# A change to a kernel

A Trainium2 kernel in raw Bass. Each change is traced through the code before it is run; then its result is given, and at the end why.

## The inputs

From the reference program:

~~~python
D_MODEL = 1024
BATCH = 1
SEQ = 512
DEPTH = 1
D_HEAD = 64
NSA_HEADS = 8
NSA_KV_HEADS = 2
NSA_GROUP = NSA_HEADS // NSA_KV_HEADS
D_NSA = NSA_HEADS * D_HEAD
D_KV = NSA_KV_HEADS * D_HEAD
N_BRANCH = 3
N_GATES = NSA_HEADS * N_BRANCH
CMP_BLOCK = 32
CMP_STRIDE = 16
CMP_HIDDEN = 256
SEL_BLOCK = 64
SEL_TOPK = 16
WINDOW = 512
Q_BLOCK = 64
GMLP_GROUPS = 8
GMLP_GROUP_DIM = 64
D_GMLP = GMLP_GROUPS * GMLP_GROUP_DIM
CHUNK = 128
D_MIX = D_NSA + D_GMLP
D_PROJ = D_NSA + 6 * D_KV + N_GATES + 2 * D_GMLP
SPLITS = (D_NSA, D_NSA + D_KV, D_NSA + 2 * D_KV, D_NSA + 3 * D_KV, D_NSA + 4 * D_KV, D_NSA + 5 * D_KV, D_NSA + 6 * D_KV, D_NSA + 6 * D_KV + N_GATES)
REL_BUCKETS = 32
REL_MAX_DIST = 128
D_FF = 2816
CONV_WIDTH = 3
EPS = 1e-6
NEG_INF = -1e30
FORCED_SCORE = 1e4
_first_inputs = first_inputs
_narrow_inputs = first_inputs
DEPTH_2 = 2
CHUNK_2 = 64
Q_BLOCK_2 = 128
ROPE_THETA = 10000.0
RMS_EPS = 1e-6
A_HEADS = D_MODEL // 128
A_HEAD_DIM = 64
IDX_HEADS = 8
def setup_inputs(seed=0):
    out = dict(first_inputs(seed))
    for name, value in second_inputs(seed + 1).items():
        if name != "x":
            out[name + "_2"] = value
    for name, value in third_inputs(seed + 2).items():
        if name != "x":
            out[name + "_3"] = value
    return out
def setup_inputs(seed=0):
    import zlib
    import numpy as np
    out = dict(_drawn_inputs(seed))
    spreads = {}
    factors = {'cmp_b1_k': 3.767, 'k_norm_cmp': 2.838}
    for name, (base, spread) in spreads.items():
        noise = np.random.default_rng([zlib.crc32(name.encode()), seed]).standard_normal(out[name].shape)
        drawn = base * np.exp(spread * noise) if base else spread * noise
        out[name] = jnp.asarray(drawn.astype(out[name].dtype))
    for name, factor in factors.items():
        out[name] = (out[name] * factor).astype(out[name].dtype)
    return out
~~~

## The kernel

This version passes the check below. Parts that the changes do not touch are left out, as marked.

~~~python
import math
from contextlib import ExitStack, contextmanager
import numpy as np
import concourse.bass as bass
from concourse import mybir
from concourse.alu_op_type import AluOpType as ALU
F32 = mybir.dt.float32
ACT = mybir.ActivationFunctionType
AX_X = mybir.AxisListType.X
P = 128
T = 512
TT = T // P
D = 1024
KD = D // P
BANK = 512
BANKS = 8
D_FF = 2816
KF = D_FF // P
CONV_K = 4
# ... lines 20 to 23 left out
UNIT = 2048
# ... lines 25 to 49 left out
        self.s_hi = over("s_hi", WORK_AT + SOURCE_AT, 2, 2, T)
        self.s_lo = over("s_lo", WORK_AT + SOURCE_AT + 4 * T, 2, 2, T)
# ... lines 52 to 62 left out
        tensor, first = next((r, a) for r, a, end in self.regions if a <= at and at + n <= end)
# ... lines 64 to 81 left out
    def bank(self, b):
        return self.psum[:, b, :]
@contextmanager
def stage(nc, *names, starts={}, from_one=()):
    mark = nc.get_next_instruction_name()
    sems = [nc.alloc_semaphore(f"{n}_{mark}") for n in names]
# ... lines 88 to 94 left out
class Count:
    def __init__(self, engine, sem, base=0):
        self.engine, self.sem, self.base, self.n = engine, sem, base, 0
# ... lines 98 to 105 left out
def hold(engine, sem, value):
    engine.wait_ge(sem, value)
    engine.nop(nofuse=True)
def pairs(n):
    return n // 2, n % 2
UNIT_SEMS = ("loaded0", "loaded1", "rounded0", "rounded1", "split0", "split1", "used0", "used1")
UNIT_STARTS = {"split0": 1, "split1": 1, "used0": 1, "used1": 1}
def load_unit(core, sp, sems, c, half, a, src):
    loaded, split = sems[0:2], sems[4:6]
    hold(sp, split[half], c + 1)
    sp.dma_start(core.raw(half, a)[:, :, 0:src.shape[2]], src).then_inc(loaded[half], 16)
def round_unit(core, act, sems, c, half, per, a=1, n=UNIT):
    loaded, rounded, used = sems[0:2], sems[2:4], sems[6:8]
# ... lines 119 to 122 left out
def rest_unit(core, dve, sems, c, half, a=1, n=UNIT):
    rounded, split = sems[2:4], sems[4:6]
# ... lines 125 to 128 left out
def load_following(core, sp, sems, following, done):
    for half, (a, src) in enumerate(following or ()):
        load_unit(core, sp, sems, done[half], half, a, src)
    for half in range(2 if following else 0):
        sp.wait_ge(sems[half], 16 * done[half] + 16)
def round_following(core, act, sems, following, done, per):
    if following:
        a, src = following[0]
        round_unit(core, act, sems, done, 0, per, a, src.shape[2])
def rest_following(core, dve, sems, following, done):
    if following:
        a, src = following[0]
        rest_unit(core, dve, sems, done, 0, a, src.shape[2])
def first_columns(weight, cols):
    return [(KD // 2, weight(half * KD // 2, 0, min(cols, BANK))) for half in range(2)]
def first_rows(weight):
    return [(2, weight(2 * half)) for half in range(2)]
LOADED, SPLIT, FIRST_SPLIT = 1, 2, 3
def prepared_starts(prepared):
    starts = dict(UNIT_STARTS)
    if prepared:
        starts.update(loaded0=16, loaded1=16)
    if prepared == SPLIT:
        starts.update(rounded0=1, split0=2)
    return starts
def walk_loads(sp, n, load, prepared):
# ... lines 155 to 158 left out
def unsplit(c, prepared):
    return range(1 if isinstance(c, int) and c == 0 and prepared == SPLIT else 0, 2)
def walk(engine, n, visit, ahead=None, first=None):
    if ahead and first is None:
        ahead(0)
    first = first or 0
# ... lines 165 to 175 left out
def three_passes(nc, bank, left, right, start, stop):
    (l_hi, l_lo), (r_hi, r_lo) = left, right
    nc.tensor.matmul(bank, l_hi, r_hi, start=start, stop=False)
    nc.tensor.matmul(bank, l_hi, r_lo, start=False, stop=False)
    return nc.tensor.matmul(bank, l_lo, r_hi, start=False, stop=stop)
def seen(core, half, a, k, lo, hi):
    b = UNIT // a
    return [w[:, half, k * b + lo:k * b + hi] for w in (core.w_hi, core.w_lo)]
def rows_product(core, src, tiles, weight, finish, prepared=0, following=None, loads=(), add=None):
    nc = core.nc
    units = tiles // 2
    chunks = -(-units // 2)
    assert units % 2 == 0 or following is None
    def halves(c):
        return range(1 if isinstance(c, int) and 2 * c + 1 == units else 2)
    with stage(nc, *UNIT_SEMS, "source_rounded", "banks_full", "finished", "extra_in", "added",
               starts={**prepared_starts(prepared), "split0": 1}) as (block, *sems):
        used = sems[6:8]
        source_rounded, banks_full, finished, extra_in, added = sems[8:13]
        by_pool = KD // 4 + 1
        @block.sync
        def _(sp):
            def load(c, j):
                for half in halves(c):
                    load_unit(core, sp, sems, c, half, 2, weight(4 * c + 2 * half))
            walk_loads(sp, chunks, load, prepared)
            for dst, view in loads:
                sp.dma_start(dst, view).then_inc(extra_in, 16)
            load_following(core, sp, sems, following, (chunks, chunks))
        @block.gpsimd
        def _(pool):
            for m in range(by_pool if add else 0):
                pool.wait_ge(finished, m + 1)
                add(nc.gpsimd, m).then_inc(added, 1)
        @block.tensor
        def _(pe):
            def multiply(c, j):
                for half in halves(c):
                    last = isinstance(c, int) and 2 * c + half == units - 1
                    pe.wait_ge(sems[4 + half], c + 2)
                    for a in range(2):
                        for m in range(KD):
                            mm = three_passes(nc, core.bank(m), seen(core, half, 2, a, m * P, (m + 1) * P),
                                              (core.s_hi[:, half, a, :], core.s_lo[:, half, a, :]),
                                              start=(isinstance(c, int) and c + half + a == 0), stop=(last and a == 1))
                            if last and a == 1:
                                mm.then_inc(banks_full, 1)
                    if not last:
                        mm.then_inc(used[half], 1)
            multiply(0, 0)
            if chunks > 2:
                with pe.Fori(1, chunks - 1) as c:
                    multiply(c, 0)
            multiply(chunks - 1, 0)
        @block.scalar
        def _(act):
            def split(c, j):
                for half in halves(c):
                    hold(act, used[half], c + 1)
                    nc.scalar.activation(core.s_hi[:, half, :, :], src[:, bass.ds(4 * c + 2 * half, 2), :],
                                         ACT.Copy).then_inc(source_rounded, 1)
                    if half in unsplit(c, prepared):
                        round_unit(core, act, sems, c, half, 1)
            split(0, 0)
            walk(act, chunks - 1, lambda c, j: split(c + 1, j))
            round_following(core, act, sems, following, chunks, 1)
        @block.vector
        def _(dve):
            def split(c, j):
                for half in halves(c):
                    dve.wait_ge(source_rounded, 2 * c + half + 1)
                    source_rest = nc.vector.tensor_tensor(
                        core.s_lo[:, half, :, :], src[:, bass.ds(4 * c + 2 * half, 2), :],
                        core.s_hi[:, half, :, :].bitcast(F32), ALU.subtract)
                    if half in unsplit(c, prepared):
                        rest_unit(core, dve, sems, c, half)
                    else:
                        source_rest.then_inc(sems[4], 1)
            split(0, 0)
            walk(dve, chunks - 1, lambda c, j: split(c + 1, j))
            rest_following(core, dve, sems, following, chunks)
            if loads:
                dve.wait_ge(extra_in, 16 * len(loads))
            for m in range(KD):
                dve.wait_ge(banks_full, m + 1)
                finish(m).then_inc(finished, 1)
            for m in range(by_pool if add else KD, KD):
                dve.wait_ge(finished, m + 1)
                add(nc.vector, m).then_inc(added, 1)
DH = 64
LAYERS_2 = 2
A_HEADS, IDX_HEADS, IDX_DIM, B_HEADS = 8, 8, 32, 4
D_A = A_HEADS * DH
D_B = B_HEADS * 2 * DH
TOPK = min(256, T // 4)
QA_AT, KA_AT, VA_AT = 0, D_A, 2 * D_A
# ... lines 272 to 281 left out
CT = CHUNK_COLS // P
class Ring:
    SEMS = ("loaded0", "loaded1", "rounded0", "rounded1", "split0", "split1", "used0", "used1")
    STARTS = {"split0": 1, "split1": 1, "used0": 1, "used1": 1}
    def __init__(self, core, sems, ready=0, turn=0):
        self.core = core
        self.loaded, self.rounded, self.split, self.used = sems[0:2], sems[2:4], sems[4:6], sems[6:8]
        self.units, self.uses, self.turn, self.ready = [0, 0], [0, 0], turn, ready
    def take(self, counts, uses):
        return Units(self, counts, uses)
class Units:
    def __init__(self, ring, counts, uses):
        self.ring, self.core = ring, ring.core
        self.slots = [(ring.turn + half) % 2 for half in range(2)]
# ... lines 296 to 298 left out
        for half, s in enumerate(self.slots):
            ring.units[s] += counts[half]
            ring.uses[s] += uses[half]
        ring.turn = (ring.turn + sum(counts)) % 2
    def load(self, sp, c, half, a, src):
        s, r = self.slots[half], self.ring
        hold(sp, r.split[s], self.at[half] + c + 1)
        sp.dma_start(self.core.raw(s, a)[:, :, 0:src.shape[2]], src).then_inc(r.loaded[s], 16)
    def round(self, act, c, half, per, a=1, n=UNIT):
# ... lines 308 to 312 left out
    def rest(self, dve, c, half, a=1, n=UNIT):
# ... lines 314 to 321 left out
    def wait_split(self, pe, c, half):
        pe.wait_ge(self.ring.split[self.slots[half]], self.at[half] + c + 2)
    def wait_used(self, engine, half, n):
        engine.wait_ge(self.ring.used[self.slots[half]], self.used_at[half] + n + 1)
    def seen(self, half, a, k, lo, hi):
        return seen(self.core, self.slots[half], a, k, lo, hi)
    def used(self, ins, half):
        ins.then_inc(self.ring.used[self.slots[half]], 1)
class Rows:
    SEMS = ("source_rounded",)
    FIRST = (4, 5, 6, 7, 0, 1, 2, 3)
    def __init__(self, ring, src, tiles, weight, sems, source_ready=None, banks_free=None, order=FIRST):
        self.core, self.src, self.weight, self.order = ring.core, src, weight, order
        self.n = tiles // 2
        self.odd = self.n % 2
        last = (self.n - 1) % 2
        counts = (self.n - self.n // 2, self.n // 2)
        self.units = ring.take(counts, [counts[h] + (KD - 1 if h == last else 0) for h in range(2)])
        self.last = (self.n - 1) // 2, last
        (self.source_rounded,) = sems
        self.source_ready, self.banks_free = source_ready, banks_free
    def halves(self, c):
        return range(1 if isinstance(c, int) and 2 * c + 1 == self.n else 2)
    def walk(self, engine, visit, first):
# ... lines 346 to 352 left out
    def load(self, sp):
# ... lines 354 to 359 left out
    def multiply(self, pe):
        core, units = self.core, self.units
# ... lines 362 to 394 left out
        rest = self.source_rest(dve, 0, 0)
# ... lines 396 to 415 left out
    def wait_bank(self, engine, m):
        c, half = self.last
        self.units.wait_used(engine, half, c + m + 1)
class Turn:
    SEMS = ("turned", "stored_act", "stored_dve")
    def __init__(self, core, jobs, others, ident, sems):
        self.core, self.jobs, self.ident, self.others = core, list(others) + list(jobs), ident, len(others)
        self.turned, self.stored_act, self.stored_dve = sems
        self.soon = self.others + 2
    def bank(self, n):
        return self.core.bank(Rows.FIRST[n % BANKS])
    def wait_stored(self, engine, n):
        engine.wait_ge((self.stored_act, self.stored_dve)[n % 2], n // 2 + 1)
    def source_ready(self, engine, tiles):
        for n in range(self.others + tiles - 2, self.others + tiles):
            self.wait_stored(engine, n)
# ... lines 432 to 437 left out
        for n, (sources, dst, scale) in enumerate(self.jobs):
# ... lines 439 to 447 left out
        sources, dst, scale = self.jobs[n]
# ... lines 449 to 462 left out
class GatedSum:
    SEMS = ("summands_in", "scaled", "added_pool", "added_dve", "source_rested")
    def __init__(self, core, rows, merged, gate, loads, sems):
        self.core, self.rows, self.merged, self.gate, self.loads = core, rows, merged, gate, loads
        self.summands_in, self.scaled, self.added_pool, self.added_dve, self.source_rested = sems
    def load(self, sp):
        for dst, view in self.loads:
            sp.dma_start(dst, view).then_inc(self.summands_in, 16)
    def source_ready(self, engine, tiles):
        engine.wait_ge(self.added_pool, tiles // 2)
        engine.wait_ge(self.added_dve, tiles // 2)
# ... lines 474 to 477 left out
    def add(self, engine, m):
        return engine.tensor_tensor(self.merged[:, m, :], self.merged[:, m, :], self.gate[:, m, :], ALU.add)
# ... lines 480 to 500 left out
    SEMS = ("first_loaded", "first_rounded")
    PIECES = 4
    def __init__(self, core, slot, units, free_after, round_at, rest_at):
        self.core, self.slot, self.units, self.free_after = core, slot, units, free_after
        self.round_at, self.rest_at = round_at, rest_at
# ... lines 506 to 510 left out
        for slot, view in self.units:
# ... lines 512 to 532 left out
    SEMS = ("residual", "gained", "rested", "squared", "summed", "sum_ready", "mean_ready", "root_ready", "inverted")
    def __init__(self, core, ones, rows, gain, by_token, sems):
        self.core, self.ones, self.rows, self.gain, self.by_token = core, ones, rows, gain, by_token is not None
# ... lines 536 to 540 left out
    def add(self, dve, m):
        self.rows.wait_bank(dve, m)
        x = self.core.x[:, m, :]
        self.core.nc.vector.tensor_tensor(x, x, self.core.bank(m), ALU.add).then_inc(self.residual, 1)
# ... lines 545 to 605 left out
    SEMS = ("scaled", "silus", "made", "biased", "convolved", "conv_steps")
    STARTS = {"made": CT + 1}
    def __init__(self, ring, norm, gate_w, up_w, hidden, conv, sems):
        self.core, self.norm, self.weights, self.hidden = ring.core, norm, (gate_w, up_w), hidden
        self.taps, self.width, self.bias = conv if conv else (None, 0, None)
        self.conv = conv
        self.units = ring.take((FF_CHUNKS,) * 2, (CT * FF_CHUNKS,) * 2)
# ... lines 613 to 619 left out
    def bank(self, j, half, m):
        return self.core.bank(4 * j + CT * half + m)
    def passes(self, j, half, m, k):
        core = self.core
        return three_passes(core.nc, self.bank(j, half, m), self.units.seen(half, KD, k, m * P, (m + 1) * P),
                            (core.h_hi[:, k, :], core.h_lo[:, k, :]), start=(k == 0), stop=(k == KD - 1))
    def multiply(self, pe):
        norm, units = self.norm, self.units
# ... lines 628 to 651 left out
        walk(pe, FF_CHUNKS, visit, first=1)
# ... lines 653 to 675 left out
        nc, scratch, width, units = self.core.nc, self.scratch, self.width, self.units
# ... lines 677 to 713 left out
        units, norm = self.units, self.norm
# ... lines 715 to 728 left out
        units, norm = self.units, self.norm
# ... lines 730 to 755 left out
    SEMS = ("stored",)
    def __init__(self, ring, norm, weight, dst, sems):
        self.core, self.norm, self.weight, self.dst = ring.core, norm, weight, dst
        n = len(CHUNKS_2)
        self.units = ring.take((n, n), (n, 4 * n))
        (self.stored,) = sems
# ... lines 762 to 766 left out
    def bank(self, c, m):
        return self.core.bank((4 * c + m) % TILE_BANKS)[:, 0:CHUNKS_2[c][1]]
    def passes(self, c, half, m, k):
        core, n = self.core, CHUNKS_2[c][1]
# ... lines 771 to 774 left out
        norm, units = self.norm, self.units
# ... lines 776 to 817 left out
        to, bank = self.dst[:, m, at:at + n], self.bank(c, m)
        for first, heads, width in ((VA_AT, A_HEADS, DH), (VB_AT, B_HEADS, 2 * DH)):
# ... lines 820 to 822 left out
        self.core.nc.scalar.activation(to, bank, ACT.Copy, scale=self.norm.stat[:, m:m + 1]).then_inc(self.stored, 1)
# ... lines 824 to 850 left out
    SEMS = ("flipped", "rounded", "rested", "doubled", "dotted", "relued", "weighed", "scaled", "masked", "picked", "dve_steps", "pool_steps")
    STARTS = {"picked": 3}
    JOBS = [(t, h) for t in range(1, TT) for h in range(IDX_HEADS)]
# ... lines 854 to 858 left out
        self.core, self.picker, self.pr, self.stored, self.rope = core, picker, pr, stored, rope
        self.chunk_mask, self.ident = chunk_mask, ident
# ... lines 861 to 869 left out
        first = self.PER_HALF * self.SCORING.index(s) + (0, 2, 4, 5)[m]
# ... lines 871 to 877 left out
        core, nc = self.core, self.core.nc
# ... lines 879 to 899 left out
        core, nc = self.core, self.core.nc
# ... lines 901 to 939 left out
        acc, weight, relu = picker.row(t, 0)[:, 0:nk], picker.iw[:, t, h:h + 1], self.relu[:, n % 4, 0:nk]
# ... lines 941 to 962 left out
    SEMS = ("gain_in", "residual", "squared", "turned", "total", "mean_ready", "root_ready", "inverted", "made_dve", "scaled",
            "made_pool", "written")
    BY_ACT = (1, 4, 6)
    def __init__(self, core, ident, ones, rows, gain, out, sems):
        self.core, self.ident, self.ones, self.rows, self.gain, self.out = core, ident, ones, rows, gain, out
# ... lines 968 to 973 left out
    def bank(self, n):
        return self.core.bank(n if n < BANKS - 1 else 0)
# ... lines 976 to 981 left out
    def load(self, sp):
        sp.dma_start(self.gain_row, self.gain.partition_broadcast(P)).then_inc(self.gain_in, 16)
    def wait_made(self, engine, n):
        by_act = sum(m in self.BY_ACT for m in range(n + 1))
# ... lines 986 to 1002 left out
        nc, last = self.core.nc, self.core.bank(BANKS - 1)
# ... lines 1004 to 1057 left out
def dense_chain(core, ones, src, out_w, gain, gate, up, down, conv=None, after=None, final=None, prepared=LOADED, turn=None, gated_sum=None):
# ... lines 1059 to 1072 left out
    starts.update(ring_loaded0=16, ring_loaded1=0 if prepared == FIRST_SPLIT else 16, ring_rounded0=int(prepared >= SPLIT))
    with stage(nc, *names, starts=starts) as (block, *all_sems):
        named = dict(zip(names, all_sems))
        own = lambda part, sems: [named[f"{part}_{n}"] for n in sems]
        ring = Ring(core, own("ring", Ring.SEMS), ready=prepared)
# ... lines 1078 to 1173 left out
def flip(core, jobs, ident, following=None, loaded=False, writes=()):
# ... lines 1175 to 1178 left out
        stored = [stored_act, stored_dve]
# ... lines 1180 to 1208 left out
        def _(act):
            if loaded:
                round_following(core, act, sems, following, 0, 1)
            store(act, 0, lambda to, what, scale: nc.scalar.activation(to, what, ACT.Copy, scale=scale))
# ... lines 1213 to 1273 left out
    def by_dve(n):
        return not meanwhile and n % TT == TT - 1
# ... lines 1276 to 1410 left out
    def by_dve(n):
        return n >= dve_from and n % TT == TT - 1
# ... lines 1413 to 1468 left out
        def _(pool):
            beside.on_pool(pool)
# ... lines 1471 to 1827 left out
        def _(pool):
            nc.gpsimd.memset(scores, NEG).then_inc(cleared, 1)
# ... lines 1830 to 1927 left out
    def load(self, sp, s):
        if s >= self.loaded_ahead:
            c, half = divmod(s, 2)
            self.units.load(sp, c, half, KD // 2, self.plan[c][1](half * KD // 2))
    def round(self, act, s):
        if s < self.steps:
            self.units.round(act, s // 2, s % 2, (1, 4)[s % 2], KD // 2, BANK)
    def rest(self, dve, s):
        if s < self.steps:
            self.units.rest(dve, s // 2, s % 2, KD // 2, BANK)
    def bank(self, n):
        return self.core.bank(n % self.banks)
# ... lines 1940 to 2149 left out
    def round(self, act, k):
        act.wait_ge(self.whole, k + 1)
        self.core.nc.scalar.activation(self.core.h_hi[:, k, :], self.full[:, k, :], ACT.Copy).then_inc(self.rounded, 1)
# ... lines 2153 to 2187 left out
    def rest(self, dve, k):
        dve.wait_ge(self.rounded, k + 1)
        self.core.nc.vector.tensor_tensor(self.core.h_lo[:, k, :], self.full[:, k, :], self.core.h_hi[:, k, :].bitcast(F32),
                                          ALU.subtract).then_inc(self.rested, 1)
# ... lines 2192 to 2203 left out
    def __init__(self, ring, plan, pr, sems):
        Columns.__init__(self, ring, plan, (None, None, 0), BANKS - RIDER_BANKS, None, sems)
        self.pr = pr
    def width(self, c):
        return min(BANK, D_PROJ - c * BANK)
    def round(self, act, s):
        if s < self.steps:
            self.units.round(act, s // 2, s % 2, (1, 4)[s % 2], KD // 2, self.width(s // 2))
    def rest(self, dve, s):
        if s < self.steps:
            self.units.rest(dve, s // 2, s % 2, KD // 2, self.width(s // 2))
# ... lines 2215 to 2261 left out
        def _(pool):
            nc.gpsimd.memset(rider.table[REL_BUCKETS:REL_BUCKETS + 1, :], NEG).then_inc(rider.table_ready, 1)
# ... lines 2264 to 2396 left out
    def __init__(self, pr, tables, scratch):
        self.pr, (self.cos64, self.sin64, self.cos32, self.sin32) = pr, tables
        self.tmp = scratch
# ... lines 2400 to 2434 left out
    def __init__(self, core, picker, picks, chunk_mask, loads, ones):
        self.core, self.picker, self.picks, self.chunk_mask, self.loads = core, picker, picks, chunk_mask, loads
        self.ones = ones
# ... lines 2438 to 2611 left out
S_HEADS, S_GROUPS, S_STATE = 16, 2, 128
S_INNER = S_HEADS * DH
G_HEADS, G_DIM = 8, 128
Z_COL = 0
XBC_COL = Z_COL + S_INNER
XBC = S_INNER + 2 * S_GROUPS * S_STATE
DT_COL = XBC_COL + XBC
# ... lines 2619 to 2627 left out
SMALL_COLS = BETA_ROW + G_HEADS
# ... lines 2629 to 2633 left out
        def _(pool):
            out, a, b = jobs[-1]
            nc.gpsimd.tensor_tensor(out, a, b, ALU.mult).then_inc(multiplied, 1)
        @block.vector
        def _(dve):
            for out, a, b in jobs[:-1]:
                nc.vector.tensor_tensor(out, a, b, ALU.mult).then_inc(multiplied, 1)
class States:
    SEMS = ("small_cleared", "small_in", "residual_saved", "small_rounded", "small_split", "made", "emptied_act", "emptied_dve", "decay_steps", "ready",
# ... lines 2643 to 2693 left out
    def by_act(self, kind, which):
        return kind in ("turn_b", "turn_rows", "turn_x") or kind == "turn_y" and (which < 4 or which % 2 == 0)
    def by_dve(self, kind, which):
        return not self.by_act(kind, which)
# ... lines 2698 to 2706 left out
    def wait_made(self, engine, kind, which):
        engine.wait_ge(self.made, self.index[kind, which] + 1)
    def bank(self, kind, which):
        return self.core.bank(BANKS - RIDER_BANKS + self.index[kind, which] % RIDER_BANKS)
# ... lines 2711 to 2736 left out
    def on_tensor(self, pe, s, m):
        for slot, kind, which in self.at(s, m):
            self.job(pe, kind, which)
    def job(self, pe, kind, which):
# ... lines 2741 to 2791 left out
        else:
            g = which // 4
            pe.wait_ge(self.scaled_act, TT + 2 * g)
            if g:
                pe.wait_ge(self.scaled_dve, 2)
# ... lines 2797 to 2804 stand in the diff
        for t in range(TT):
            i = slice(t * P, (t + 1) * P)
# ... lines 2807 to 2810 left out
    def keep_x(self, act, t, g):
        self.wait_made(act, "turn_x", (t, g))
        self.core.nc.scalar.copy(self.xs[:, t, g * 4 * P:(g + 1) * 4 * P], self.bank("turn_x", (t, g))
                                 ).then_inc(self.emptied_act, 1)
    def keep_y(self, act, k):
        self.wait_made(act, "turn_y", k)
        self.core.nc.scalar.activation(self.y_T[:, k, :], self.bank("turn_y", k), ACT.Copy, scale=self.norm_cols[:, k:k + 1]
                                       ).then_inc(self.emptied_act, 1)
    def scale_y(self, act, t, g):
        y = self.xs[:, t, g * 4 * P:(g + 1) * 4 * P]
        n = g * TT + t
        self.core.nc.scalar.activation(y, y, ACT.Copy, scale=self.ms[:, 2, n:n + 1]).then_inc(self.scaled_act, 1)
# ... lines 2823 to 2827 left out
    def on_scalar(self, act, s):
# ... lines 2829 to 2843 left out
        if s == 5:
# ... lines 2845 to 2851 left out
            nc.scalar.copy(flat(self.beta_tok), bank[:, at:at + TT * G_HEADS]).then_inc(self.emptied_act, 1)
# ... lines 2853 to 2869 left out
                self.scale_y(act, t, 0)
    def between(self, act, c, m):
# ... lines 2872 to 2883 stand in the diff
            self.steps = Count(dve, self.decay_steps)
            dve.wait_ge(self.small_rounded, 1)
            nc.vector.tensor_tensor(self.small_lo, self.small_w.rearrange("p k n -> p (k n)"), self.small_hi.bitcast(F32),
                                    ALU.subtract).then_inc(self.small_split, 1)
# ... lines 2888 to 2891 left out
        if s == 6:
            self.wait_made(dve, "last", 0)
            nc.vector.tensor_copy(self.last.rearrange("p t h -> p (t h)"), self.bank("last", 0)[:, 0:TT * ROWS]
                                  ).then_inc(self.emptied_dve, 1)
# ... lines 2896 to 3028 left out
    def end_vector(self, dve):
        nc = self.core.nc
        for t in range(1, TT):
            y, z = self.y_and_z(t, 1)
            self.wait_kept(dve, "past", (1, t))
            nc.vector.tensor_tensor(y, y, self.past[:, t - 1, :], ALU.add).then_inc(self.added, 1)
        for t in (2, 3):
            y, z = self.y_and_z(t, 1)
            dve.wait_ge(self.added, t)
            dve.wait_ge(self.columns.stored, 20)
            nc.vector.tensor_tensor(y, y, z, ALU.mult).then_inc(self.added, 1)
        dve.wait_ge(self.added, 5)
# ... lines 3041 to 3055 stand in the diff
        self.wait_kept(pool, "head", self.PER_GROUP - 1)
        for t in range(1, TT):
            y, z = self.y_and_z(t, 0)
            self.wait_kept(pool, "past", (0, t))
            nc.gpsimd.tensor_tensor(y, y, self.past[:, t - 1, :], ALU.add).then_inc(self.pool_steps, 1)
        pool.wait_ge(self.columns.stored, 16)
# ... lines 3062 to 3067 left out
        pool.wait_ge(self.columns.stored, 20)
        for t in range(2):
            y, z = self.y_and_z(t, 1)
# ... lines 3071 to 3076 stand in the diff
    def __init__(self, core, ident, ones, rows, first, second, words, sems):
        self.core, self.ident, self.ones, self.rows, self.first, self.second = core, ident, ones, rows, first, second
        self.pair = words[:, 0:2 * KD].rearrange("p (k c) -> p k c", c=2)
        self.both = words[:, 2 * KD:3 * KD]
        self.warm = words[:, 3 * KD:3 * KD + 1]
# ... lines 3082 to 3089 left out
    def prepare(self, dve):
# ... lines 3091 to 3093 left out
        v.tensor_tensor(self.both, self.first, self.second, ALU.mult).then_inc(self.paired, 1)
    def add(self, dve, m):
        self.rows.wait_bank(dve, m)
        x = self.core.x[:, m, :]
        self.core.nc.vector.tensor_tensor(x, x, self.core.bank(m), ALU.add).then_inc(self.residual, 1)
# ... lines 3099 to 3150 left out
    def round(self, act, k):
        act.wait_ge(self.whole, k + 1)
        self.core.nc.scalar.activation(self.core.h_hi[:, k, :], self.full[:, k, :], ACT.Copy).then_inc(self.rounded, 1)
    def rest(self, dve, k):
        dve.wait_ge(self.rounded, k + 1)
        self.core.nc.vector.tensor_tensor(self.core.h_lo[:, k, :], self.full[:, k, :], self.core.h_hi[:, k, :].bitcast(F32),
                                          ALU.subtract).then_inc(self.rested, 1)
    def finish(self, dve, k):
        x = self.core.x[:, k, :]
        if k == 0:
            dve.wait_ge(self.spread, 2)
        self.core.nc.vector.scalar_tensor_tensor(out=x, in0=x, scalar=self.first[:, k:k + 1], in1=self.core.bank(7),
# ... lines 3163 to 3174 stand in the diff
    with stage(nc, *names, starts=starts) as (block, *all_sems):
        named = dict(zip(names, all_sems))
        own = lambda part, sems: [named[f"{part}_{n}"] for n in sems]
        ring = Ring(core, own("ring", Ring.SEMS), ready=FIRST_SPLIT, turn=1)
        turned = Turn(core, *turn, own("turn", Turn.SEMS))
        rows_out = Rows(ring, src, KD, out_w, own("out", Rows.SEMS), turned.source_ready, turned.banks_free)
        norm = Norm(core, ones, rows_out, gain, None, own("norm", Norm.SEMS))
        gated = Gated(ring, norm, gate, up, hidden, None, own("gated", Gated.SEMS))
        rows_down = Rows(ring, hidden, KF, down, own("down", Rows.SEMS), gated.hidden_ready, gated.banks_free)
# ... lines 3184 to 3189 stand in the diff
            rows_out.load(sp)
            rider.load_small(sp)
            gated.load(sp)
            rows_down.load(sp)
# ... lines 3194 to 3199 stand in the diff
                follow.wait_loaded(sp, 0, half)
        @block.tensor
        def _(pe):
            turned.on_tensor(pe)
            rows_out.multiply(pe)
            gated.multiply(pe)
            rows_down.multiply(pe)
            norms.total_up(pe)
            norms.spread_out(pe)
# ... lines 3209 to 3215 stand in the diff
        @block.scalar
        def _(act):
# ... lines 3218 to 3228 left out
            for k in range(KD):
                norms.round(act, k)
                if k == KD // 2 - 1:
                    columns.round(act, 1)
# ... lines 3233 to 3245 stand in the diff
            rows_out.rest_first(dve)
            turned.on_vector(dve, False)
# ... lines 3248 to 3265 left out
            for k in range(KD):
                norms.finish(dve, k)
            for s in range(1, columns.steps):
# ... lines 3269 to 3279 stand in the diff
            "turned_stored", "rows_in0", "rows_in1", "rows_in2", "keys_scaled", "products", "differences",
            "decay_ready", "decay_kept", "exp_ready", "used", "lasts", "queries_scaled")
# ... lines 3282 to 3285 left out
    def __init__(self, core, columns, ident, keep, qkv, k_tok, v_tok, couple_T, attn_T, sums_tok, last_sum,
                 last_decay, merged, hot, drams, sems):
# ... lines 3288 to 3332 left out
    def on_tensor(self, pe, s, m):
# ... lines 3334 to 3474 left out
        def _(pe):
            for s in range(columns.steps):
                columns.multiply(pe, s, rider)
        @block.gpsimd
        def _(pool):
            rider.on_pool(pool)
# ... lines 3481 to 3816 left out
class Third:
    KX, KQ = XBC // P, QKV // P
    def __init__(self, core, a, rows_dram, drams):
        self.core, self.rows_dram, self.drams = core, rows_dram, drams
        KX, KQ = self.KX, self.KQ
# ... lines 3822 to 3837 left out
        rows = lambda v: v.rearrange("(k p) -> k p", p=P)
# ... lines 3839 to 3842 left out
        loads = ([(self.keep, a["upper"]), (self.masks, a["levels"].rearrange("l p i -> p l i")),
# ... lines 3844 to 3862 left out
    def state_parts(self, a):
        core, KX, chunk, gate = self.core, self.KX, self.chunk, self.merged
        x_T, bc = core.work(4096, KD, T), core.work(16384, 2 * S_GROUPS, T)
        z, xs, xdt = core.work(4096, TT, S_INNER), core.work(8192, TT, S_INNER), core.work(12288, TT, S_INNER)
        plan = ([(Columns.CONVOLVED, chunk(XBC_COL + S_INNER, 0), lambda m: bc[:, m, :], ACT.Silu, KD)]
# ... lines 3868 to 3871 left out
                + [(Columns.BY_FEATURE, chunk(GATE_S_COL, c), lambda m, c=c: gate[:, 4 * c + m, :], ACT.Sigmoid, None)
                   for c in range(2)])
        conv = (self.conv_s[:, 0:CONV_K * KX], self.conv_s[:, CONV_K * KX:(CONV_K + 1) * KX], KX)
        states = dict(keep=self.keep, d_skip=self.d_skip, x_T=x_T, b_T=bc[:, 0:S_GROUPS, :], small_loads=self.small_loads,
                      c_T=bc[:, S_GROUPS:2 * S_GROUPS, :], xs=xs, xdt=xdt, y_T=self.y_T, z=z, small_w=self.small_w,
# ... lines 3877 to 3883 stand in the diff
    conv_g, keep, masks, hot = third.conv_g, third.keep, third.masks, third.hot
# ... lines 3885 to 3893 stand in the diff
    couple_T, attn_T = v_T, core.work(0, G_HEADS, T)
    gate = core.work(8192, KD, T)
    gz_dram = drams["gz"].rearrange("(t p) d -> p t d", p=P)
    plan = ([(Columns.CONVOLVED, chunk(QKV_COL, c), lambda m, c=c: qkv[:, 4 * c + m, :], ACT.Silu, 4 * c)
# ... lines 3898 to 3915 left out
    up = lambda k, lo, n, tiles: ffn(k, lo + D_FF, n, tiles)
# ... lines 3917 to 3919 left out
def shape_constants():
# ... lines 3921 to 3926 left out
    def tiles(m):
# ... lines 3928 to 3959 left out
def build(nc, a, bias_rows, out):
    sum_rows = nc.dram_tensor("sum_rows", (S_HEADS, T), F32).ap()
    drams = {n: nc.dram_tensor(f"kept_{n}", dims, F32).ap() for n, dims in (
# ... lines 3963 to 3970 left out
    third = Third(core, a, sum_rows, drams)
# ... lines 3972 to 3987 left out
~~~

## The check

Each version is built for the chip and then run in the instruction-level simulator with its race detector on. The run must end, and the outputs must be finite and agree with the reference within bounds. A version can fail by a data race, a semaphore race, a deadlock, NaN or inf, wrong values, a read of memory that it has not written, or a refusal by the build. The simulator fills memory that was never written with NaN and refuses most reads of bytes that still belong to an earlier tile.

## Change 1, to the kernel above

~~~diff
--- before.py
+++ after.py
@@ -2797,8 +2797,12 @@
             for t in range(TT):
                 mm = nc.tensor.transpose(bank[:, t * P:(t + 1) * P], self.xs[:, t, which * P:(which + 1) * P], self.ident)
         mm.then_inc(self.made, 1)
-    def end_tensor(self, pe):
-        self.on_tensor(pe, 14, 0)
+    def end_tensor(self, pe, k):
+        self.job(pe, "turn_y", k)
+    def source_ready(self, act, tiles):
+        act.wait_ge(self.emptied_act, sum(self.by_act(k, w) for _, k, w in self.JOBS[0:self.index["turn_y", tiles - 1] + 1]))
+        act.wait_ge(self.emptied_dve, sum(self.by_dve(k, w) for _, k, w in self.JOBS[0:self.index["turn_y", tiles - 1] + 1]))
+        self.wait_made(act, "past", (1, TT - 1))
     def clip(self, act, h):
         nc, d = self.core.nc, self.decay[:, h % self.RING, :]
         act.wait_ge(self.rows_in[h % self.RING], 16 * (h // self.RING) + 16)
@@ -2872,12 +2876,15 @@
         if c == 6 and m >= 2:
             for k in range(2 * m - 4, 2 * m - 2):
                 self.keep_y(act, k)
+            if m == 2:
+                self.first_source(act, 0)
+    def wait_bank_empty(self, pe, m):
+        n = max(n for n in range(len(self.JOBS)) if BANKS - RIDER_BANKS + n % RIDER_BANKS == m)
+        self.wait_emptied(pe, n)
     def end_scalar(self, act):
         self.take_root(act, 1)
         for t in range(2):
             self.scale_y(act, t, 1)
-        for k in (4, 6):
-            self.keep_y(act, k)
     def start(self, dve, s):
         nc = self.core.nc
         if s == 0:
@@ -3041,15 +3048,17 @@
         dve.wait_ge(self.gated, TT + 2)
         self.sum_squares(dve, 1, range(TT))
         self.mean(dve, 1)
+    def end_scales(self, dve):
+        nc = self.core.nc
         self.invert(dve, 1)
         dve.wait_ge(self.inverted, 2)
         for t in (2, 3):
             y, z = self.y_and_z(t, 1)
             nc.vector.tensor_scalar(y, y, self.ms[:, 2, TT + t:TT + t + 1], None, ALU.mult).then_inc(self.scaled_dve, 1)
-        for k in (5, 7):
-            self.wait_made(dve, "turn_y", k)
-            nc.vector.tensor_scalar(self.y_T[:, k, :], self.bank("turn_y", k), self.norm_cols[:, k:k + 1], None, ALU.mult
-                                    ).then_inc(self.emptied_dve, 1)
+    def end_keep(self, dve, k):
+        self.wait_made(dve, "turn_y", k)
+        self.core.nc.vector.tensor_scalar(self.y_T[:, k, :], self.bank("turn_y", k), self.norm_cols[:, k:k + 1], None, ALU.mult
+                                          ).then_inc(self.emptied_dve, 1)
     def on_pool(self, pool):
         nc = self.core.nc
         nc.gpsimd.memset(self.small_w, 0.0).then_inc(self.small_cleared, 1)
@@ -3071,6 +3080,60 @@
             if t:
                 pool.wait_ge(self.added, t)
             nc.gpsimd.tensor_tensor(y, y, z, ALU.mult).then_inc(self.gated, 1)
+class StatesOut:
+    SEMS = ("source_rounded", "merged")
+    FIRST, SECOND = (3, 4, 0, 1, 2), (5, 6, 7)
+    def __init__(self, ring, src, weight, merged, columns, rider, sems):
+        self.core, self.merged_to, self.columns, self.rider = ring.core, merged, columns, rider
+        self.source_rounded, self.merged = sems
+        self.rows = Rows(ring, src, KD, weight, (self.source_rounded,), source_ready=rider.source_ready)
+        self.stored = self.columns.stored
+    def load(self, sp):
+        self.rows.load(sp)
+    def passes(self, half, a, m, start=False, stop=False):
+        core, units = self.core, self.rows.units
+        return three_passes(core.nc, core.bank(m), units.seen(half, 2, a, m * P, (m + 1) * P),
+                            (core.s_hi[:, units.slots[half], a, :], core.s_lo[:, units.slots[half], a, :]),
+                            start=start, stop=stop)
+    def multiply(self, pe):
+        units, rider, entries = self.rows.units, self.rider, 4 * len(self.columns.plan)
+        for half in range(2):
+            units.wait_split(pe, 0, half)
+            for a in range(2):
+                for i, m in enumerate(self.FIRST):
+                    if half + a == 0:
+                        pe.wait_ge(self.stored, entries - len(self.FIRST) + i + 1)
+                    self.passes(half, a, m, start=(half + a == 0))
+                if half:
+                    for k in ((4, 5, 6), (7,))[a]:
+                        rider.end_tensor(pe, k)
+        for half in range(2):
+            for a in range(2):
+                for i, m in enumerate(self.SECOND):
+                    if half + a == 0:
+                        rider.wait_bank_empty(pe, m)
+                    mm = self.passes(half, a, m, start=(half + a == 0))
+            units.used(mm, half)
+        for half in range(2):
+            units.wait_split(pe, 1, half)
+            for a in range(2):
+                for m in range(KD):
+                    mm = self.passes(half, a, m, stop=(half == 1 and a == 1))
+                    if a == 1 and (half or m == KD - 1):
+                        units.used(mm, half)
+    def round_weights(self, act, n):
+        self.rows.units.round(act, n // 2, n % 2, 1)
+    def round_source(self, act, n):
+        self.rows.split_source(act, n // 2, n % 2)
+    def rest_weights(self, dve, n):
+        self.rows.units.rest(dve, n // 2, n % 2)
+    def rest_source(self, dve, n):
+        self.rows.source_rest(dve, n // 2, n % 2)
+    def merge(self, dve):
+        for m in range(KD):
+            self.rows.wait_bank(dve, m)
+            v = self.merged_to[:, m, :]
+            self.core.nc.vector.tensor_tensor(v, v, self.core.bank(m), ALU.mult).then_inc(self.merged, 1)
 class TwoNorms:
     SEMS = ("paired", "residual", "squared", "total", "mean_ready", "root_ready", "steps", "inverted", "diag_act", "diag_dve",
             "spread", "whole", "rounded", "rested", "final")
@@ -3163,12 +3226,14 @@
                                                  op0=ALU.mult, op1=ALU.mult).then_inc(self.final, 1)
     def ready(self, pe, k):
         pe.wait_ge(self.rested, k + 1)
-def chain_into_states(core, ident, ones, src, out_w, gain, gate, up, down, first, second, words, plan, conv, following, states, turn):
+def chain_into_states(core, ident, ones, src, out_w, gain, gate, up, down, first, second, words, plan, conv, product, following,
+                      states, turn):
     nc = core.nc
     hidden = core.work(0, KF, T)
     parts = [("ring", Ring.SEMS, Ring.STARTS), ("out", Rows.SEMS, {}), ("norm", Norm.SEMS, {}),
              ("gated", Gated.SEMS, Gated.STARTS), ("down", Rows.SEMS, {}), ("norms", TwoNorms.SEMS, {}),
-             ("columns", Columns.SEMS, {}), ("states", States.SEMS, {}), ("turn", Turn.SEMS, {})]
+             ("columns", Columns.SEMS, {}), ("states", States.SEMS, {}), ("turn", Turn.SEMS, {}),
+             ("product", StatesOut.SEMS, {})]
     names = [f"{part}_{n}" for part, sems, _ in parts for n in sems]
     starts = {f"{part}_{n}": v for part, _, own in parts for n, v in own.items()}
     starts.update(ring_loaded1=16, ring_rounded1=1)
@@ -3184,6 +3249,8 @@
         norms = TwoNorms(core, ident, ones, rows_down, first, second, words, own("norms", TwoNorms.SEMS))
         columns = Columns(ring, plan, conv, BANKS - RIDER_BANKS, None, own("columns", Columns.SEMS))
         rider = States(core, columns, ident, residual_final=norms.final, sems=own("states", States.SEMS), **states)
+        states_out = StatesOut(ring, *product, columns, rider, own("product", StatesOut.SEMS))
+        rider.first_source = states_out.round_source
         follow = ring.take((1, 1), (1, 1))
         @block.sync
         def _(sp):
@@ -3194,6 +3261,7 @@
             for s in range(columns.steps):
                 columns.load(sp, s)
                 rider.on_sync(sp, s)
+            states_out.load(sp)
             for half, (a, src) in enumerate(following):
                 follow.load(sp, 0, half, a, src)
             for half in range(2):
@@ -3209,7 +3277,7 @@
             columns.multiply_first(pe, rider, norms.ready)
             for s in range(1, columns.steps):
                 columns.multiply(pe, s, rider)
-            rider.end_tensor(pe)
+            states_out.multiply(pe)
         @block.gpsimd
         def _(pool):
             rider.on_pool(pool)
@@ -3233,13 +3301,21 @@
             for s in range(1, columns.steps):
                 columns.round(act, s + 1)
                 if s == columns.steps - 1:
-                    follow.round(act, 0, 0, 1)
+                    states_out.round_weights(act, 0)
                 if s % 2 == 0:
                     columns.last_silu(act, s // 2 - 1)
                 rider.on_scalar(act, s)
                 if s % 2:
                     columns.store(act, s // 2, rider)
+            states_out.round_weights(act, 1)
+            states_out.round_source(act, 1)
             rider.end_scalar(act)
+            for k in (4, 6):
+                rider.keep_y(act, k)
+            for n in (2, 3):
+                states_out.round_source(act, n)
+                states_out.round_weights(act, n)
+            follow.round(act, 0, 0, 1, KD // 2, BANK)
         @block.vector
         def _(dve):
             turned.on_vector(dve, True)
@@ -3269,11 +3345,22 @@
                 rider.start(dve, s)
                 columns.rest(dve, s + 1)
                 if s == columns.steps - 1:
-                    follow.rest(dve, 0, 0)
+                    states_out.rest_weights(dve, 0)
                 rider.on_vector(dve, s)
                 if s % 2:
                     columns.convolve(dve, s // 2)
             rider.end_vector(dve)
+            states_out.rest_source(dve, 0)
+            states_out.rest_weights(dve, 1)
+            states_out.rest_source(dve, 1)
+            rider.end_scales(dve)
+            for k in (5, 7):
+                rider.end_keep(dve, k)
+            for n in (2, 3):
+                states_out.rest_source(dve, n)
+                states_out.rest_weights(dve, n)
+            follow.rest(dve, 0, 0, KD // 2, BANK)
+            states_out.merge(dve)
 class Deltas:
     SEMS = ("merged_saved", "cleared", "hot_ready", "squared", "summed", "mean_ready",
             "root_ready", "inverted", "factors_ready", "factors_saved", "k_factors", "q_factors", "normed", "turned",
@@ -3877,7 +3964,7 @@
                       bias_col=self.bias_col, log_col=self.log_col, sums_tok=self.sums_tok, steps_tok=self.steps_tok,
                       beta_tok=self.beta_tok, norm_cols=self.cols[:, KD:2 * KD],
                       drams=(self.x_dram, self.rows_dram, self.drams["deltas"]))
-        return plan, conv, first_rows(self.w_proj_s), states
+        return plan, conv, (self.y_T, self.w_proj_s, gate), first_columns(self.section(QKV_COL), QKV), states
 def third_block(core, a, third, ident, ones, out):
     nc = core.nc
     KQ, section, chunk, drams, cols = third.KQ, third.section, third.chunk, third.drams, third.cols
@@ -3885,9 +3972,6 @@
     sums_tok, beta_tok, last_sum, last_decay = third.sums_tok, third.beta_tok, third.last_sum, third.last_decay
     w_proj_g, w_out, merged = third.w_proj_g, third.w_out, third.merged
     x_dram, merged_dram, gate_dram = third.x_dram, third.merged_dram, third.gate_dram
-    rows_product(core, third.y_T, KD, third.w_proj_s,
-                 lambda m: nc.vector.tensor_tensor(merged[:, m, :], merged[:, m, :], core.bank(m), ALU.mult),
-                 prepared=SPLIT, following=first_columns(section(QKV_COL), QKV))
     qkv = core.work(4096, KQ, T)
     q_T, k_T, v_T = (qkv[:, n * G_HEADS:(n + 1) * G_HEADS, :] for n in range(3))
     k_tok, v_tok = core.work(16384, TT, D), core.work(20480, TT, D)
~~~

### Trace

1. The diff, hunk by hunk.
- `end_tensor` runs one `turn_y` job. A new `source_ready` waits on `emptied_act`, `emptied_dve` and the `made` count of `past`.
- `between` calls `first_source(act, 0)` at c=6, m=2. `wait_bank_empty` is added, and `keep_y` 4 and 6 leave `end_scalar`.
- `end_vector` is cut into three parts: `end_vector`, `end_scales`, `end_keep`.
- `StatesOut` is new. It uses banks 0–7, `s_hi`/`s_lo`, ring units, and the semaphores `source_rounded` and `merged`.
- `chain_into_states` gains `product`, and its sync, tensor, scalar and vector queues gain calls.
- `state_parts` returns the product and a column-shaped `following`. `third_block` loses its `rows_product`.

2. Do the ring counts agree? `Rows` with KD=8 tiles gives n=4, unit counts (2, 2), last half 1, and uses (2, 2+7=9). In `multiply`, the SECOND loop increments `used` once per half. In chunk 1, half 0 increments at m=7 only, for 2 in all. Half 1 increments at each of the 8 values of m, for 9. `wait_bank(m)` asks for `used_at + (1+m+1) + 1 = used_at + m + 3`. The start of 1, the first use and m+1 more give exactly that. The counts agree.

3. Does `follow` still begin in the same slot? `ring.turn = (ring.turn + sum(counts)) % 2`, and 4 more units leave the turn as it was. The calls `follow.round(act, 0, 0, 1, KD // 2, BANK)` and `follow.rest(dve, 0, 0, KD // 2, BANK)` fit the signatures `(…, per, a, n)` and `(…, a, n)`. They also match `first_columns`, with a=4 and width 512. This replaces what `round_following` did in the removed product.

4. Are the FIRST banks free? Columns use bank n % `self.banks`, constructed with BANKS - RIDER_BANKS. SECOND = (5, 6, 7) suggests three rider banks and so five column banks. The plan's visible index c=6 is the last gate chunk, so 7 entries give 28 banks' worth. The waits are 24, 25, 26, 27, 28, for entries 23 to 27, which lie in banks 3, 4, 0, 1, 2. That is the order of FIRST, so each bank has been emptied before its `start=True` matmul. The value 24 is reached during the store of c=5, well before the end of the step loop.

5. Are the SECOND banks free? `wait_bank_empty` picks the last job in each bank and calls `wait_emptied`. The `turn_y` jobs 4–7 are issued earlier on the same PE queue, and their copies by ScalarE (4, 6) and VectorE (5, 7) do not need the SECOND matmuls. This closes on the printed lines, apart from the body of `wait_emptied` and the JOBS list, which are left out.

6. Which event tells PE that the split source is ready? PE runs `units.wait_split(pe, 0, half)` and then reads `core.s_hi[:, units.slots[half], a, :]` and the matching `s_lo`. `wait_split` is `split[slot] >= at + c + 2`, and `split` starts at 1. So for half 0, one increment for this unit is enough. The question is whether that increment follows the source's split.

7. In `rows_product`, VectorE issues the source subtraction first and then `rest_unit`, which carries the increment of `split`. Where the weights were split beforehand, `source_rest.then_inc(sems[4], 1)` carries it instead. Either way, the increment belongs to an instruction at or after the write of `s_lo`. In `Rows`, the line `rest = self.source_rest(dve, 0, 0)` likewise takes the returned instruction in hand. The body of `source_rest` is left out, but the only semaphore that `Rows` owns is `source_rounded`, the one ScalarE raises.

8. The new VectorE order for n=0: at s = 13 = steps-1, `states_out.rest_weights(dve, 0)` runs before `rider.on_vector(dve, 13)`. It is `units.rest(dve, 0, 0)`, which supplies the single increment. Only after `rider.on_vector`, the convolve call and the whole of `end_vector` comes `states_out.rest_source(dve, 0)`. `split` for unit 0 has therefore reached its value before `s_lo` slot 0 is written. `rest_source` discards the returned instruction, and its wrapper attaches nothing.

9. Does another wait close this gap for half 0? PE's remaining wait is `stored`, at 24 for bank 3. ScalarE's own write of `s_hi` slot 0 is `first_source(act, 0)`, issued in `between` at c=6, m=2. That falls after stored reaches 24, so the wait does not cover even `s_hi`. The wait for 28 on bank 2 may come after the ScalarE write, but it says nothing of VectorE. PE's last jobs inside the step loop need `scaled_act` at 4 and emptied banks, not the end of `end_vector`. `source_rounded` is waited on by no printed PE line. Nothing printed orders PE's first reads of `s_hi`/`s_lo` slot 0 after their writers.

10. Half 1 has the same shape. VectorE issues `rest_source(0)`, `rest_weights(1)`, `rest_source(1)`. The increment on `rest_weights(1)` covers source 0 but comes before source 1 is written. PE's `wait_split(pe, 0, 1)` can pass while `s_lo` slot 1 is still being written. For n=2 and n=3 the order is source and then weights, so chunk 1 is guarded. The disagreement between the two chunks confirms the reading of step 7.

11. Could the run hang before this? `first_source` makes ScalarE wait for `past (1, 3)` to be made and for VectorE's emptied jobs up to `turn_y` 1. The JOBS list is left out, so a cycle there cannot be traced. Later on, `end_scales` needs the root from `take_root(act, 1)`. That follows `round_source(1)`, whose VectorE counts come from work before `end_scales`. `turn_y` 4 needs `scaled_act` 6 = 4 + 2 and `scaled_dve` 2, both produced without any use of the new product. No cycle is visible.

12. Arity: the caller is left out. The returned tuple follows the new parameter order `plan, conv, product, following, states`, so a starred call would fit.

13. Weighing. The engines are independent and ordered only by semaphores, as the Trainium skill's architecture page states. PE's chunk 0 matmuls read `s_hi` and `s_lo` on the strength of a `split` count that the weights alone satisfy, while the source's writes come far later on ScalarE and VectorE. This holds on every schedule and would be met at the first half 0 matmul. Stale source would also give wrong values, but the race detector should speak first. The forecast is an unordered access between the matmul's read and the source split's write.

Verdict before the run: it fails with a data race (chance of passing: 12 in 100).

### Result

The version failed with a data race.

~~~text
RaceCondition: Single-core race (core 0)
WRITE(s_hi_58) without proper synchronization with prior op READ(s_hi_58) which is PE instruction #10130, but this WRITE is only synchronized with PE instructions through #10106.
Prior Instruction I-16429 :  PE Matmult wait:S[columns_stored_I-14141]>=25 out=[dt.float32@psum_set+2048:[[4096, 128], [1, 512]]] in=[dt.float32r@s_hi_58_set:[[2048, 128], [1, 512]], dt.float32r@w_hi_56_set+512:[[4096, 128], [1, 128]]] start_tensor_calc=True stop_tensor_calc=False tile_size=(128, 128) tile_position=(0, 0) 
Current Instruction I-17268 : ACT Activation out=[dt.float32r@s_hi_58_set:[[2048, 128], [1, 1024]]] in=[dt.float32@work_53_set+12288:[[25600, 128], [1, 1024]], 0, 1, 0] func=ActivationFunctionType.Copy  update:S[product_source_rounded_I-14141]++1
~~~

## Trying a fix

Steps 8 to 10 found it: the matmul `#10130` (`columns_stored` 25, bank 4) reads `s_hi` slot 0, and ScalarE's I-17268 writes it afterwards, ordered only through `#10106`. Each `rest_weights` must follow its half's `rest_source`, so that `split` covers both `s_hi` and `s_lo`.

~~~diff
--- before.py
+++ after.py
@@ -3345,13 +3345,11 @@
                 rider.start(dve, s)
                 columns.rest(dve, s + 1)
-                if s == columns.steps - 1:
-                    states_out.rest_weights(dve, 0)
                 rider.on_vector(dve, s)
                 if s % 2:
                     columns.convolve(dve, s // 2)
             rider.end_vector(dve)
-            states_out.rest_source(dve, 0)
-            states_out.rest_weights(dve, 1)
-            states_out.rest_source(dve, 1)
+            for n in range(2):
+                states_out.rest_source(dve, n)
+                states_out.rest_weights(dve, n)
             rider.end_scales(dve)
             for k in (5, 7):
~~~

`wait_split` now passes only after a subtraction that follows the source's, and that one waits for `source_rounded`. The number of increments is unchanged. `end_vector` needs nothing from the new product, so the later `split` should close no cycle; the next load into that slot only waits longer. The left-out bodies of `source_rest` and `split_source`, and whatever shares bytes with `s_lo`, remain the risk of a second fault. Chance of passing: 77 in 100.

The patched version passed the check.

The run confirms the reordering: no race, deadlock or wrong value remains under the check; the patched version was not run on a chip. It cures the fault by making `split` follow each source's subtraction. It gives up the early `rest_weights(dve, 0)` in the last column step, while the early `round_weights(act, 0)` stays. That `source_rest` waits for `source_rounded`, and that `Units.rest` raises `split`, rests on left-out bodies. The reorderings of half 0 and half 1 were not tested apart, and the message names half 0 alone.

## Why change 1 failed

The deciding rule, from the Trainium skill's architecture page, is that engines are ordered only by semaphores: a count that the weights raise before the source's last write says nothing of the source. In `rows_product`, whose call the change removed, the source subtraction preceded `rest_unit` or itself incremented `sems[4]`, so the awaited count covered both. A chip could be harmed: the first matmuls could multiply stale source bytes (not run).

The trace in hindsight. The forecast was right. Steps 8 and 9 decided it, through the early `rest_weights(dve, 0)` and the absence of a PE wait on the source. Step 13 named the first half 0 matmul, which is on bank 3; the message pairs the write with a matmul on bank 4. Steps 5, 7, 8 and 11 rested partly on left-out lines (`wait_emptied`, `source_rest`, `Units.rest`, JOBS). The patched version ends without a hang, which bears out step 11, and its pass agrees with step 7's reading of the order. Step 10's half 1 gap is closed there by `rest_source` before `rest_weights` in both halves.

To carry over. When a product is split so that weights are prepared ahead of their source, check that the matmul also awaits a count raised after the source's last write, on the same semaphore or on another. A count that the weights alone raise before that write is not enough.
